# A change to a kernel

A Trainium2 kernel in raw Bass. Each change is traced through the code before it is run; then its result is given, and at the end why.

## The inputs

From the reference program:

~~~python
D_MODEL = 1024
BATCH = 1
SEQ = 256
DEPTH = 2
CHUNK = 64
LEFT_CHUNKS = 8
BAND = (LEFT_CHUNKS + 1) * CHUNK
HEAD_DIM = 64
N_HEADS_A = 8
N_HEADS_C = 8
WIDTH_A = N_HEADS_A * HEAD_DIM
WIDTH_C = N_HEADS_C * HEAD_DIM
POOL_WINDOWS = (2, 4, 8, 16)
N_POOL_GROUPS = 4
POOL_GROUP_DIM = 128
WIDTH_B = N_POOL_GROUPS * POOL_GROUP_DIM
REL_CLIP = 128
N_REL = 2 * REL_CLIP + 1
N_BRANCHES = 3
D_FF = 2816
Q_BLOCK = 128
N_MOD = 9
EPS = 1e-6
NEG_INF = -1e30
SPLIT_SIZES = (WIDTH_A, WIDTH_A, WIDTH_A, WIDTH_B, WIDTH_C, WIDTH_C, WIDTH_C, N_HEADS_C, N_BRANCHES * D_MODEL)
D_IN = sum(SPLIT_SIZES)
SPLIT_POINTS = tuple(int(p) for p in np.cumsum(SPLIT_SIZES)[:-1])
HEADS_PER_GROUP = 8
DILATION_GROUPS = ((128, 1), (512, 4), (2048, 16))
N_GROUPS = len(DILATION_GROUPS)
N_ATTN_HEADS = N_GROUPS * HEADS_PER_GROUP
QKV_WIDTH = N_ATTN_HEADS * HEAD_DIM
ATTN_OUT = HEADS_PER_GROUP * HEAD_DIM
CONV_WIDTH = D_MODEL
CONV_K = 3
NUM_BUCKETS = 32
MAX_DISTANCE = 2048
BLOCK = 128
def setup_inputs(seed=0):
    out = dict(first_inputs(seed))
    for name, value in second_inputs(seed + 1).items():
        if name != "x":
            out[name + "_2"] = value
    return out
def setup_inputs(seed=0):
    import zlib
    import numpy as np
    out = dict(_drawn_inputs(seed))
    spreads = {}
    factors = {'qk_gain': 7.405, 'pool_scale': 3.37}
    for name, (base, spread) in spreads.items():
        noise = np.random.default_rng([zlib.crc32(name.encode()), seed]).standard_normal(out[name].shape)
        drawn = base * np.exp(spread * noise) if base else spread * noise
        out[name] = __import__('jax').numpy.asarray(drawn.astype(out[name].dtype))
    for name, factor in factors.items():
        out[name] = (out[name] * factor).astype(out[name].dtype)
    return out
~~~

## The kernel

This version passes the check below. Parts that the changes do not touch are left out, as marked.

~~~python
from contextlib import ExitStack
import numpy as np
import concourse.bass as bass
from concourse import mybir
F32 = mybir.dt.float32
F32R = mybir.dt.float32r
ALU = mybir.AluOpType
ACT = mybir.ActivationFunctionType
AX_X = mybir.AxisListType.X
P = 128
D = 1024
S = 256
TT = S // P
DEPTH = 2
D_FF = 2816
HEAD = 64
GROUPS2 = 3
REL = 257
TAB = 384
EPS = 1e-6
NEG = -1e30
POOL_W = (2, 4, 8, 16)
SLOTS = 4
RAW = 4
STAGES = [("f", ("a", "b")[layer // 2], "f")[sub] for layer in range(4) for sub in range(3)]
UNITS = {"f": 33, "a": 36, "b": 48}
BLOCKS = (512, 256, 512, 512, 512, 512)
LAST = len(BLOCKS) - 1
SIDE = 1
PARTS = tuple(c // 256 for c in BLOCKS)
def ffn_units():
    gate, up, down, n = [], [], [], 0
    for i, parts in enumerate(PARTS):
        gate.append(n)
        up.append(n + parts)
        n += 2 * parts
        if i:
            down.append(n)
            n += PARTS[i - 1]
    down.append(n)
    return gate, up, down
GATE, UP, DOWN = ffn_units()
FIRST_COL = tuple(sum(BLOCKS[:i]) for i in range(len(BLOCKS)))
A_Q, A_K, A_V, B_U, C_Q, C_K, C_V, F_LIN, G_LIN = 0, 512, 1024, 1536, 2048, 2560, 3072, 3584, 3592
COLS_A = [("u", B_U), ("gb", G_LIN + D), ("gb", G_LIN + D + 512), ("q", A_Q), ("k", A_K), ("wb", None),
          ("q", C_Q), ("k", C_K), ("v", A_V), ("v", C_V),
          ("g", G_LIN), ("g", G_LIN + 512), ("g", G_LIN + 2 * D), ("g", G_LIN + 2 * D + 512)]
G_A, WA, WC, WO_A = 20, 28, 30, 32
WB = 10
TAKEN_A = [(0, 0), (1, 0), (0, 1), (1, 1), (2, 0), (2, 1), (8, 0), (8, 1), (9, 0), (9, 1),
           (10, 0), (10, 1), (11, 0), (11, 1), (12, 0), (12, 1), (13, 0), (13, 1)]
SUM_HEAD = 3
BANK_A = {0: 0, 1: 2, 2: 0, 3: 2, 4: 0, 6: 2, 7: 0, 8: 2, 9: 0, 10: 0, 11: 0, 12: 0, 13: 0}
PART_A = [0, 1, 2, 3, 4, 6, 7, 8, 9, 10, 11, 12, 13]
QK_A = (3, 4, 6, 7)
QKV2 = 1536
CONV2 = 3 * QKV2
BLOCKS_B = [("gc", CONV2 + 3 * D), ("gc", CONV2 + 3 * D + 512)] + [("v", 2 * QKV2 + 512 * i) for i in range(3)]
CHUNKS_B = ([(n, CONV2 + o + 256 * i) for i in range(4) for n, o in (("cc", D), ("ch", 2 * D))]
            + [("cb", CONV2 + 256 * i) for i in range(4)]
            + [("q", 256 * i) for i in range(6)] + [("k", QKV2 + 256 * i) for i in range(6)])
WCONV, G_B, WATTN, WO_B = 22, 38, 42, 44
TAKEN_B = [(0, 0), (1, 0), (0, 1), (1, 1), (2, 0), (2, 1), (3, 0), (3, 1), (4, 0), (4, 1),
           (5, 0), (5, 1), (6, 0), (6, 1)]
BANK_B = {0: 0, 1: 2, 2: 0, 3: 2, 4: 0, 5: 0, 6: 0}
def chunk_unit(j):
    return 10 + j if j < 12 else 14 + j
HEADS = {"a": 16, "b": 8}
TURNS = {"a": 1, "b": 3}
TURN_STEP, VALUE_STEP = {"a": 2, "b": 1}, {"a": 3, "b": 2}
HALVES_AT = {"f": ((4, 7), (10, 12), (15, 17), (20, 22), (24, 26), (28, 30)),
             "a": ((4, 5), (7, 9), (11, 13), (15, 17), (20, 22), (24, 26)),
             "b": ((4, 5), (8, 10), (14, 16), (26, 28), (30, 32), (34, 36))}
# ... lines 74 to 80 stand in the diff
class Signal:
    def __init__(self, sem, per, start=0):
        self.sem, self.start = sem, start
        self.base = [start + sum(per[k] for k in STAGES[:s]) for s in range(len(STAGES) + 1)]
    def at(self, s, k):
        return self.base[s] + k
def build(nc, t, out):
    ctx = ExitStack()
    with ctx:
        def sb(name, shape, dt=F32):
            return ctx.enter_context(nc.sbuf_tensor(name, shape, dt))
        def ps(name, shape):
            return ctx.enter_context(nc.psum_tensor(name, shape, F32))
        def signal(name, f=0, a=0, b=0, start=0):
            return Signal(ctx.enter_context(nc.semaphore(name)), {"f": f, "a": a, "b": b}, start)
        proj_at = -(-nc.sbuf_base // 32) * 32
        proj = sb("proj", [P, 32, S])
        w_extra = nc.alloc_sbuf_tensor_at("w_extra", [P, 2, 2, 2048], F32R, offset=proj_at)
        x = sb("x", [P, TT, D])
        h = sb("h", [P, 8, 2, S], F32R)
        work = sb("work", [P, TT, D])
        raw = sb("raw", [P, RAW, 2048])
        w_both_at = -(-nc.sbuf_base // 32) * 32
        w_both = sb("w_both", [P, SLOTS, 2, 2048], F32R)
        first_w = nc.alloc_sbuf_tensor_at("first_w", [P, 4, 8, 512], F32, offset=w_both_at)
        ada_sum = sb("ada_sum", [P, 512])
        y_at = -(-nc.sbuf_base // 32) * 32
        y = sb("y", [P, 8, 2, S], F32R)
        probs_odd = nc.alloc_sbuf_tensor_at("probs_odd", [P, 1152], F32, offset=y_at + 4 * 2 * S * 4)
        logits_odd = nc.alloc_sbuf_tensor_at("logits_odd", [P, 768], F32, offset=y_at + (4 * 2 * S + 1152) * 4)
        scale_all = sb("scale_all", [P, D])
        shift_all = sb("shift_all", [P, D])
        gate_all = sb("gate_all", [P, D])
        tok = sb("tok", [P, TT, 1536])
        temp = sb("temp", [P, 1152])
        probs_t = sb("probs_t", [P, 1152])
        bias_at = -(-nc.sbuf_base // 32) * 32
        bias_t = sb("bias_t", [P, 2, 768])
        ada_in_bias = nc.alloc_sbuf_tensor_at("ada_in_bias", [P, 2, 512], F32R, offset=bias_at)
        ada_in_y = nc.alloc_sbuf_tensor_at("ada_in_y", [P, 2, 512], F32R, offset=y_at + 4 * 2 * S * 4)
        moved_in_bias = nc.alloc_sbuf_tensor_at("moved_in_bias", [P, 512], F32, offset=bias_at + 4 * 512)
        moved_in_y = nc.alloc_sbuf_tensor_at("moved_in_y", [P, 512], F32, offset=y_at + 4 * 2 * S * 4 + 4 * 512)
        const = sb("const", [P, CONSTS])
        params = sb("params", [P, PARAMS])
        seed = sb("seed", [P, 512])
        c_act = sb("c_act", [P, 2, 8])
        squares = sb("squares", [P, TT, 2])
        norms = sb("norms", [P, 3, TT])
        var, root, rstd = norms[:, 0, :], norms[:, 1, :], norms[:, 2, :]
        ones_r = sb("ones_r", [P, 1], F32R)
        head_sq = sb("head_sq", [P, TT, 8])
        head_root = sb("head_root", [P, TT, 8])
        head_rstd = sb("head_rstd", [P, TT, 8])
        eps = sb("eps", [P, 2])
        cum_both = nc.alloc_sbuf_tensor_at("cum_both", [P, S], F32R, offset=bias_at + 4 * S)
        f_raw = bias_t[:, 1, 2 * S:2 * S + 64].rearrange("p (k n) -> p k n", k=8)
        f_val = bias_t[0:8, 1, S:2 * S]
        f_abs = bias_t[0:8, 1, 2 * S:3 * S]
        logf = bias_t[:, 0, 2 * S:3 * S].rearrange("p (t n) -> p t n", t=TT)
# ... lines 140 to 244 left out
        ada_folded = signal("ada_folded", 6, 0, 6)
        mod_ready = signal("mod_ready", 6, 6, 6, 2)
        gain_landed = signal("gain_landed", 16, 16, 16, 16)
        x_ready = signal("x_ready", 4, 4, 4)
        squares_ready = signal("squares_ready", 4, 4, 4)
        var_ready = signal("var_ready", 2, 2, 2)
        root_ready = signal("root_ready", 2, 2, 2)
        normed = signal("normed", 4, 8, 8)
        h_turned = signal("h_turned", 4, 8, 8)
        h_high_ready = signal("h_high_ready", 4, 8, 8)
        h_ready = signal("h_ready", 4, 8, 8)
        chain = signal("chain")
        silu_ready = signal("silu_ready", 12)
        hidden_ready = signal("hidden_ready", 12)
        hidden_turned = signal("hidden_turned", 12)
        hidden_high = signal("hidden_high", 12)
        hidden_split = signal("hidden_split", 12)
        taken = signal("taken", 0, 18, 14)
        side_landed = signal("side_landed", 0, 48, 0)
        pool_d_done = signal("pool_d_done", 0, 1, 0)
        pool_d_ready = signal("pool_d_ready", 0, 4, 0)
        pool_y_done = signal("pool_y_done", 0, 1, 0)
        pool_high = signal("pool_high", 0, 4, 0)
        pool_ready = signal("pool_ready", 0, 4, 0)
        head_squared = signal("head_squared", 0, 8, 0)
        head_summed = signal("head_summed", 0, 8, 0)
        head_rooted = signal("head_rooted", 0, 8, 0)
        head_normed = signal("head_normed", 0, 8, 0)
        head_turned = signal("head_turned", 0, 8, 0)
        qk_ready = signal("qk_ready", 0, 8, 12)
        f_split = signal("f_split", 0, 2, 0)
        f_done = signal("f_done", 0, 1, 0)
        f_ready = signal("f_ready", 0, 1, 0)
        f_abs_ready = signal("f_abs_ready", 0, 1, 0)
        logf_turned = signal("logf_turned", 0, 1, 0)
        logf_ready = signal("logf_ready", 0, 1, 0)
        cum_high = signal("cum_high", 0, 1, 0)
        pick_ready = signal("pick_ready")
        ones_ready = signal("ones_ready")
        step_act = signal("step_act", 0, 2, 0)
        cum_done = signal("cum_done", 0, 2, 0)
        cum_ready = signal("cum_ready", 0, 3, 0)
        copied_c = signal("copied_c", 0, 0, 4)
        conv_in = signal("conv_in", 0, 0, 4)
        conv_ready = signal("conv_ready", 0, 0, 4)
        conv_times = signal("conv_times", 0, 0, 4)
        conv_high = signal("conv_high", 0, 0, 4)
        conv_split = signal("conv_split", 0, 0, 4)
        heads = {"a": 16, "b": 8}
        scores_done = signal("scores_done", 0, 32, 32)
        odd_added = signal("odd_added", 0, 0, 8)
        logits_ready = signal("logits_ready", 0, 32, 16)
        exp_ready = signal("exp_ready", 0, 32, 16)
        probs_ready = signal("probs_ready", 0, 32, 16)
        turned_done = signal("turned_done", 0, 16, 24)
        turned_ready = signal("turned_ready", 0, 16, 24)
        out_done = signal("out_done", 0, 8, 4)
        y_high_ready = signal("y_high_ready", 0, 8, 4)
        y_ready = signal("y_ready", 0, 8, 4)
        bias_landed = [signal(f"bias_landed{i}", 0, 64, 64) for i in range(2)]
        gates_ready = signal("gates_ready", 0, 2, 1)
        acc_taken = signal("acc_taken", 0, 12, 8)
        table_stored = signal("table_stored")
        rows_landed = signal("rows_landed")
        const_landed = signal("const_landed")
        x_landed = signal("x_landed")
        table_landed = signal("table_landed")
        first_landed = [[signal(f"first_landed{q}_{part}") for part in range(2)] for q in range(4)]
        first_shift = signal("first_shift")
        bias_row_landed = signal("bias_row_landed")
        zeros_ready = signal("zeros_ready")
        params_turned = signal("params_turned")
        params_ready = signal("params_ready")
        c_ready = signal("c_ready")
        c_spread = signal("c_spread")
        first_part = signal("first_part")
        first_done = signal("first_done")
        table_ready = signal("table_ready")
        tables_stored = signal("tables_stored")
        result_ready = signal("result_ready")
        result_stored = signal("result_stored")
        ada_cols = [t["w_ada_all"].rearrange("l (k p) n -> l p k n", p=P)[i] for i in range(4)]
        cols4 = lambda a: a.rearrange("(e k p) n -> e p k n", p=P, k=4)
        cols8 = lambda a: a.rearrange("(k p) n -> p k n", p=P)
        rows2 = lambda a: a.rearrange("(c k p) n -> c p k n", p=P, k=2)
        table_store = nc.dram_tensor("table_store", (40, P, TAB), F32, kind="Internal").ap()
        table_rows = bass.AP(tensor=table_store.tensor, offset=P - 1,
                             ap=[[P * TAB, 40], [TAB - 1, P], [1, S]])
        table_groups = [bass.AP(tensor=table_store.tensor, offset=P - 1 + (20 * half + 8) * P * TAB,
                                ap=[[P * TAB, 4], [TAB - 1, P], [4 * P * TAB, 3], [1, S]]) for half in range(2)]
        tables = nc.dram_tensor("tables", (40, TAB), F32, kind="Internal").ap()
        block = ctx.enter_context(nc.Block())
        def unit_source(s, k):
            if s == 0:
                k = {1: 2, 2: 1}.get(k, k)
            layer, l = s // 3, (s // 3) % 2
            if STAGES[s] == "f":
                i = 0 if s % 3 == 0 else 1
                for n in range(len(BLOCKS)):
                    c0, c = FIRST_COL[n], BLOCKS[n]
                    if n == SIDE and GATE[n] <= k <= UP[n]:
                        return cols4(t["ffn_side_all"][layer, i])[k - GATE[n]], 4
                    for name, first in (("ffn_gate_all", GATE[n]), ("ffn_up_all", UP[n])):
                        if first <= k < first + PARTS[n]:
                            return cols4(t[name][layer, i][:, c0:c0 + c])[k - first], 4
                    if DOWN[n] <= k < DOWN[n] + PARTS[n]:
                        a = t["ffn_down_all"][layer, i][c0:c0 + c, :]
                        return rows2(a)[k - DOWN[n]], 2
            if STAGES[s] == "a":
                if k < WA:
                    name, c0 = COLS_A[k // 2]
                    if name == "wb":
                        return rows2(t["w_branch"][l, 1])[k - WB], 2
                    return cols4(t["w_in"][l][:, c0:c0 + 512])[k % 2], 4
                if k < WC:
                    return rows2(t["w_branch"][l, 0])[k - WA], 2
                if k < WO_A:
                    return rows2(t["w_branch"][l, 2])[k - WC], 2
                return rows2(t["w_out"][l])[k - WO_A], 2
            w_in = t["w_in_2"][l]
            if k < 10:
                c0 = BLOCKS_B[k // 2][1]
                return cols4(w_in[:, c0:c0 + 512])[k % 2], 4
            if k < WCONV or 26 <= k < G_B:
                c0 = CHUNKS_B[k - 10 if k < WCONV else k - 14][1]
# ... lines 370 to 387 left out
        for s, kind in enumerate(STAGES):
            for k in range(UNITS[kind]):
                items.append(("unit", s, k, 0))
                items.extend(("half", s, p, part) for p in range(len(ada_pairs(s))) for part in range(2)
                             if HALVES_AT[kind][p][part] == k)
        for m, item in enumerate(items):
            item_of[item] = m
        def raw_of(*item):
            m = item_of[item]
            return raw[:, m % RAW, :], raw_landed[m % RAW].sem, 16 * (m // RAW + 1)
        FIRST_AT = (0, D, 512, D + 512)
        first_bias = [gate_all[0:1, 0:512], temp[0:1, 0:512], gate_all[0:1, 512:1024], temp[0:1, 512:1024]]
        def first_acc(q):
            return acc[:, 512 * q:512 * q + 512]
        @block.sync
        def _(sp):
            def wait_free(m):
                if m < RAW:
                    return
                what, s, k, part = items[m - RAW]
                if what == "unit":
                    sp.wait_ge(low_ready.sem, first_unit[s] + k + 1)
                else:
                    sp.wait_ge(ada_part.sem, ada_part.at(s, 8 * k + 4 * part + 4))
            def load(m):
                what, s, k, part = items[m]
                wait_free(m)
                if what == "unit":
                    src, split = unit_source(s, k)
                else:
                    name, layer, c0 = ada_pairs(s)[k]
                    src, split = ada_cols[layer][:, 4 * part:4 * part + 4, c0:c0 + 512], 4
                    if part == 0:
                        if (s, k) == (0, 0):
                            sp.wait_ge(zeros_ready.sem, 2)
                        else:
                            sp.wait_ge(ada_part.sem, ada_part.at(s, 8 * k - 7))
                        sp.dma_start(seed[0:1, :], t["bias_ada"][layer:layer + 1, c0:c0 + 512]
                                     ).then_inc(seed_landed.sem, 16)
                sp.dma_start(raw[:, m % RAW, :].rearrange("p (k n) -> p k n", k=split), src
                             ).then_inc(raw_landed[m % RAW].sem, 16)
            def load_gain(s):
                sp.wait_ge(normed.sem, normed.at(s, 4))
                sp.dma_start(scale_all[:, :], t["gains"][s + 1, :].partition_broadcast(P)).then_inc(gain_landed.sem, 16)
            sp.dma_start(tok_f[0:PARAMS, 2048:2048 + P], t["rows"]).then_inc(rows_landed.sem, 16)
            sp.dma_start(const[:, :], t["const"]).then_inc(const_landed.sem, 16)
            def first_load(q):
                for part in range(2):
                    c0 = FIRST_AT[q]
                    sp.dma_start(first_w[:, q, 4 * part:4 * part + 4],
                                 ada_cols[0][:, 4 * part:4 * part + 4, c0:c0 + 512]
                                 ).then_inc(first_landed[q][part].sem, 16)
            first_load(0)
            first_load(1)
            sp.dma_start(x[:, :, :], t["x"].rearrange("b (t p) n -> p (b t) n", p=P)).then_inc(x_landed.sem, 16)
            load(0)
            load(1)
            first_load(2)
            first_load(3)
            for m, (what, s, k, part) in enumerate(items):
                if m >= 2:
# ... lines 449 to 458 stand in the diff
            for tt in range(TT):
                sp.wait_ge(result_ready.sem, 2 * tt + 2)
                sp.dma_start(out[0, P * tt:P * tt + P, :], work[:, tt, :]).then_inc(result_stored.sem, 16)
            sp.wait_ge(result_stored.sem, 32)
        @block.scalar
        def _(act):
            activate = nc.scalar.activation
            def high(s, k):
                if k >= UNITS[STAGES[s]]:
                    s, k = s + 1, k - UNITS[STAGES[s]]
                if s > 11:
                    return
                n = first_unit[s] + k
                src, landed, count = raw_of("unit", s, k, 0)
                act.wait_ge(landed, count)
                if unit_before[n] is not None:
                    act.wait_ge(used.sem, unit_before[n] + 1)
                elif s and k < 2 and STAGES[s - 1] == "f":
                    wait_used(s - 1, 1)
                elif s and k < 2:
                    act.wait_ge(scores_done.sem, scores_done.at(s, 0))
                    if k:
                        act.wait_ge(acc_taken.sem, acc_taken.at(s, 0))
                elif k >= 2:
                    act.wait_ge(first_done.sem, 2 if k < 4 else 4)
                activate(halves_of[n][0], src, ACT.Copy).then_inc(high_ready.sem, 1)
                for p in splits_behind(s, k):
                    if STAGES[s] == "b" and p == 4:
                        wait_used(s, WCONV + 3)
                    act.wait_ge(ada_used.sem, ada_used.at(s, p))
                    act.wait_ge(ada_part.sem, ada_part.at(s, 8 * p + 8))
                    if folded(s):
                        activate(fold_places(s, p)[3], ada_sum[64:P, :], ACT.Copy).then_inc(ada_moved.sem, 1)
                    else:
                        activate(ada_pieces(s, p)[0], ada_sum[:, :], ACT.Copy).then_inc(ada_high_ready.sem, 1)
                if folded(s):
                    for p in splits_behind(s, k, 2):
                        act.wait_ge(ada_folded.sem, ada_folded.at(s, split_number(s, p)))
                        activate(fold_places(s, p)[0], ada_sum[0:64, :], ACT.Copy).then_inc(ada_high_ready.sem, 1)
            def wait_used(s, k):
                act.wait_ge(used.sem, used.at(s, k + 1))
            def modulate(s, k):
                p = ADA_AT[STAGES[s]].get(k)
                if p is None or p >= len(ada_pairs(s)) or ada_pairs(s)[p][0] == "scale":
                    return
                dst = gate_all if ada_pairs(s)[p][0] == "gate" else shift_all
                act.wait_ge(ada_used.sem, ada_used.at(s, p + 1))
                activate(dst[:, 512 * (p % 2):512 * (p % 2) + 512], ada_bank(s, p), ACT.Copy
                         ).then_inc(mod_ready.sem, 1)
            def square(s, tt, half):
                if s:
                    act.wait_ge(x_ready.sem, x_ready.at(s - 1, 2 * tt + half + 1))
                else:
                    act.wait_ge(x_landed.sem, 16)
                activate(half_of(work, tt, half), half_of(x, tt, half), ACT.Square,
                         accum_out=squares[:, tt, half:half + 1]).then_inc(squares_ready.sem, 1)
            def norm(s, tt):
                square(s, tt, 0)
                square(s, tt, 1)
                act.wait_ge(squares_ready.sem, squares_ready.at(s, 2 * tt + 2))
                act.wait_ge(var_ready.sem, var_ready.at(s, tt + 1))
                activate(root[:, tt:tt + 1], squares[:, tt, 1:2], ACT.Sqrt, scale=1.0 / D,
# ... lines 521 to 542 left out
                    high(s, 3)
                norm(s, 1)
            def ffn(s):
                def silu(n, tt):
                    if tt == 0:
                        act.wait_ge(part_done.sem, part_done.at(s, gate_count(n)))
                    elif n == SIDE:
                        wait_used(s, UP[n])
                    else:
                        wait_used(s, UP[n] - 1 if s or n else 2)
                    if n:
                        act.wait_ge(hidden_ready.sem, hidden_ready.at(s, 2 * (n - 1) + tt + 1))
                    activate(silu_at(tt, BLOCKS[n]), bank[tt][:, 0:BLOCKS[n]], ACT.Silu).then_inc(silu_ready.sem, 1)
                def high_of_hidden(n, tt):
                    act.wait_ge(hidden_turned.sem, hidden_turned.at(s, 2 * n + tt + 1))
                    if n >= 2:
                        wait_used(s, DOWN[n - 2] + PARTS[n - 2] - 1)
                    c = BLOCKS[n]
                    first = 4 * (n % 2)
                    activate(y_high[:, first:first + c // P, tokens(tt)], fours(bank[2 + tt][:, 0:c]), ACT.Copy
                             ).then_inc(hidden_high.sem, 1)
                silu(0, 0)
                if s:
                    for half in range(2):
                        high_of_h(s, 1, half)
                high(s, 4)
                silu(0, 1)
                high(s, 5)
                high_of_hidden(0, 0)
                high(s, 6)
                high(s, 7)
                for n in range(1, LAST + 1):
                    for k in range(GATE[n], UP[n]):
                        if k == GATE[n]:
                            if n == 1:
                                high_of_hidden(0, 1)
                            else:
                                high_of_hidden(n - 1, 0)
                                high_of_hidden(n - 1, 1)
                        if k == UP[n] - 1 and n != SIDE:
                            silu(n, 0)
                            silu(n, 1)
                        high(s, k + 4)
                    if n == SIDE:
                        silu(n, 0)
                        silu(n, 1)
                    for k in range(UP[n], DOWN[n - 1] + (PARTS[n - 1] if n < LAST else 0)):
                        modulate(s, k)
                        high(s, k + 4)
                high_of_hidden(LAST, 0)
                high_of_hidden(LAST, 1)
                early(s)
            def evacuate(s, j, tt, table, dst, func=ACT.Copy):
                activate(dst, bank[(BANK_A if STAGES[s] == "a" else BANK_B)[j] + tt][:, :], func
                         ).then_inc(taken.sem, 1)
            def bias_load(s, i):
                src = table_groups[i // 4][i % 4] if STAGES[s] == "b" else table_rows[(s // 3) % 2 * 20 + i]
                dst = bias_t[:, i % 2, :]
# ... lines 601 to 607 stand in the diff
                for half, logits in enumerate(logit_places(STAGES[s], i)):
                    c = 2 * (i % 2) + half
                    act.wait_ge(logits_ready.sem, logits_ready.at(s, 2 * i + half + 1))
                    activate(logits, logits, ACT.Exp, bias=neg_top[:, c:c + 1], accum_out=total[:, c:c + 1]
                             ).then_inc(exp_ready.sem, 1)
                if i + 2 < 8:
                    bias_load(s, i + 2)
            def sigmoid(s, k):
                g = proj_f[:, 4096 + 2048 * k:6144 + 2048 * k]
                act.wait_ge(taken.sem, taken.at(s + 1, 0))
                activate(g, g, ACT.Sigmoid).then_inc(gates_ready.sem, 1)
            def attention(s, copy_gate, gates_from):
                kind = STAGES[s]
                wide, turns, count = {"a": P, "b": 3 * P}[kind], TURNS[kind], HEADS[kind]
                def out_pair(tile):
                    act.wait_ge(out_done.sem, out_done.at(s, tile + 1))
                    activate(y_high[:, tile, :], small[:, S:2 * S], ACT.Copy).then_inc(y_high_ready.sem, 1)
                for i in range(count + TURN_STEP[kind] + 1):
                    pair_at = i - VALUE_STEP[kind] - 1
                    if pair_at >= 0 and pair_at % 2 == 0:
                        out_pair(pair_at // 2)
                    m = i - TURN_STEP[kind]
                    if 0 <= m < count:
                        for part in range(turns):
                            n = turns * m + part
                            w = 3 * wide // turns
                            act.wait_ge(turned_done.sem, turned_done.at(s, n + 1))
                            activate(turned_place(kind, m)[:, w * part:w * part + w], turned[n % 2][:, 0:w], ACT.Copy
                                     ).then_inc(turned_ready.sem, 1)
                    if i < count and (kind, i) != ("b", 0):
                        exps(s, i)
                    if (kind, i) == ("a", count + 1):
                        sigmoid(s, 0)
                    if i % 4 == 3 and i < count:
                        copy_gate(i // 4, 0)
                    if i % 2 == 0 and 0 < i <= count:
                        if i % 4 == 0:
                            copy_gate(i // 4 - 1, 1)
                        high(s, gates_from + i // 2 - 1 + 4)
            def end_of_mixer(s, first_out):
                high(s, first_out + 2)
                for half in range(2):
                    high_of_h(s, 0, half, 4)
                high(s, first_out + 3)
                early(s)
                for half in range(2):
                    high_of_h(s, 1, half, 4)
            def mixer_a(s):
                l = (s // 3) % 2
                u = lambda tt: tok[:, tt, 512:1024]
                def squares_of_heads(i, tt):
                    j = QK_A[i]
                    if tt == 0:
                        act.wait_ge(part_done.sem, part_done.at(s, PART_A.index(j) + 1))
                    else:
                        wait_used(s, 2 * j + 1)
                    if i:
                        act.wait_ge(head_summed.sem, head_summed.at(s, 2 * (i - 1) + tt + 1))
# ... lines 666 to 859 left out
        def _(dve):
# ... lines 861 to 867 left out
            def low(s, k, with_sums=True):
                if k >= UNITS[STAGES[s]]:
                    s, k = s + 1, k - UNITS[STAGES[s]]
                if s > 11:
                    return
                n = first_unit[s] + k
                dve.wait_ge(high_ready.sem, n + 1)
                tensor(halves_of[n][1], raw_of("unit", s, k, 0)[0], halves_of[n][0].bitcast(F32), ALU.subtract
                       ).then_inc(low_ready.sem, 1)
                if folded(s):
                    for p in splits_behind(s, k):
                        dve.wait_ge(ada_moved.sem, ada_moved.at(s, split_number(s, p)))
                        tensor(ada_sum[0:64, :], ada_sum[0:64, :], fold_places(s, p)[3], ALU.add
                               ).then_inc(ada_folded.sem, 1)
                    for p in splits_behind(s, k, 2):
                        high_part, low_part, _, _ = fold_places(s, p)
                        dve.wait_ge(ada_high_ready.sem, ada_high_ready.at(s, split_number(s, p)))
                        tensor(low_part, ada_sum[0:64, :], high_part.bitcast(F32), ALU.subtract).then_inc(ada_split.sem, 1)
                else:
                    for p in splits_behind(s, k):
                        high_part, low_part = ada_pieces(s, p)
                        dve.wait_ge(ada_high_ready.sem, ada_high_ready.at(s, split_number(s, p)))
                        tensor(low_part, ada_sum[:, :], high_part.bitcast(F32), ALU.subtract).then_inc(ada_split.sem, 1)
                if with_sums:
                    sums(s, k)
# ... lines 893 to 915 left out
            def scale_ready(s, k):
                p = ADA_AT[STAGES[s]].get(k)
# ... lines 918 to 967 left out
            def begin(s):
                update(s - 1, 0, 0)
                update(s - 1, 0, 1)
                if s < 12 and STAGES[s - 1] != "f":
                    low(s, 1)
                norm(s, 0)
                if s < 12:
                    first = 2 if STAGES[s] == "f" else 1
                    low(s, first)
                    low_of_h(s, 0, 0)
                    low_of_h(s, 0, 1)
                    if first == 1:
                        low(s, 2)
                update(s - 1, 1, 0)
                update(s - 1, 1, 1)
                if s < 12:
                    low(s, 3)
                norm(s, 1)
            def early(s, between=None):
                if s < 11:
                    low(s + 1, 0)
                if between:
                    between()
                if s < 11:
                    if STAGES[s + 1] == "f":
                        low(s + 1, 1)
            def ffn(s):
                def product(n, tt):
                    c = BLOCKS[n]
                    dve.wait_ge(silu_ready.sem, silu_ready.at(s, 2 * n + tt + 1))
                    if n == SIDE:
                        pass
                    elif tt == 0:
                        dve.wait_ge(part_done.sem, part_done.at(s, gate_count(n) + 1))
                    else:
                        wait_used(s, UP[n] + PARTS[n] - 1)
                    tensor(hidden_at(tt, c), silu_at(tt, c), up_bank(n, tt)[:, 0:c], ALU.mult
                           ).then_inc(hidden_ready.sem, 1)
                def low_of_hidden(n, tt):
                    c = BLOCKS[n]
                    dst = slice(4 * (n % 2), 4 * (n % 2) + c // P)
                    dve.wait_ge(hidden_high.sem, hidden_high.at(s, 2 * n + tt + 1))
                    tensor(y_low[:, dst, tokens(tt)], fours(bank[2 + tt][:, 0:c]),
                           y_high[:, dst, tokens(tt)].bitcast(F32), ALU.subtract).then_inc(hidden_split.sem, 1)
                if s:
                    for half in range(2):
                        low_of_h(s, 1, half)
                product(0, 0)
                low(s, 4)
                if s == 0:
                    product(0, 1)
                    low_of_hidden(0, 0)
                    low(s, 5)
                    low(s, 6)
                    low(s, 7, with_sums=False)
                    low_of_hidden(0, 1)
                    sums(s, 7)
                else:
                    low(s, 5)
                    low_of_hidden(0, 0)
                    product(0, 1)
                    low(s, 6)
                    low(s, 7)
                for n in range(1, LAST + 1):
                    for k in range(GATE[n], DOWN[n - 1] + (PARTS[n - 1] if n < LAST else 0)):
                        if k == GATE[n]:
                            if n > 1:
# ... lines 1035 to 1046 stand in the diff
                early(s, lambda: scale_ready(s, DOWN[LAST]))
            def attention(s, gates_from):
                kind = STAGES[s]
                groups, ago, count, values = {"a": 1, "b": GROUPS2}[kind], TURN_STEP[kind], HEADS[kind], VALUE_STEP[kind]
                grouped = lambda a: a.rearrange("p (g n) -> p g n", g=groups)
                def out_pair(tile):
                    dve.wait_ge(y_high_ready.sem, y_high_ready.at(s, tile + 1))
                    tensor(y_low[:, tile, :], small[:, S:2 * S], y_high[:, tile, :].bitcast(F32), ALU.subtract
                           ).then_inc(y_ready.sem, 1)
                def logits(m):
                    forget = m >= 8
                    if m >= 2:
                        dve.wait_ge(turned_done.sem, turned_done.at(s, TURNS[kind] * (m - 1)))
                    if not forget:
                        dve.wait_ge(bias_landed[m % 2].sem, bias_landed[m % 2].at(s, 16 * (m // 2 + 1)))
                    if kind == "a" and not forget:
                        linked(nc.vector.memset(bias_t[0:HEAD, m % 2, 192:256], NEG))
                    for half, (score, logit) in enumerate(zip(score_places(kind, m), logit_places(kind, m))):
                        c = 2 * (m % 2) + half
                        dve.wait_ge(scores_done.sem, scores_done.at(s, 4 * m + 4 if kind == "b" else
                                                                    2 * (m - m % 2) + 4))
                        if forget:
                            bias = causal[:, 128:256] if half == 0 else causal[:, 0:256]
                            linked(fused(out=logit, in0=score, scalar=cum_q[:, half, m - 8:m - 7], in1=bias,
                                         op0=ALU.add, op1=ALU.add))
                        else:
                            bias = grouped(bias_t[:, m % 2, 0:groups * S])
                            if half == 0:
                                bias = bias[:, :, 128:256]
                            if kind == "b" and m % 2:
                                tensor(grouped(logit)[:, 1, :], odd_scores[half], bias[:, 1, :], ALU.add
                                       ).then_inc(odd_added.sem, 1)
                                linked(tensor(grouped(logit)[:, 0:3:2, :], score[:, 0:3:2, :],
                                              bias[:, 0:3:2, :], ALU.add))
                                dve.wait_ge(odd_added.sem, odd_added.at(s, m + half))
                            else:
                                linked(tensor(grouped(logit), score if kind == "b" else grouped(score), bias, ALU.add))
                        nc.vector.tensor_reduce(neg_top[:, c:c + 1], logit, AX_X, ALU.max, negate=True
                                                ).then_inc(logits_ready.sem, 1)
                def normalize(m):
                    for half, logit in enumerate(logit_places(kind, m)):
                        c = 2 * (m % 2) + half
                        dve.wait_ge(exp_ready.sem, exp_ready.at(s, 2 * m + half + 1))
                        linked(nc.vector.reciprocal(share[:, c:c + 1], total[:, c:c + 1]))
                        nc.vector.tensor_scalar(logit, logit, share[:, c:c + 1], None, ALU.mult
                                                ).then_inc(probs_ready.sem, 1)
                def begin_heads():
                    logits(0)
                    if kind == "a":
                        return
                    normalize(0)
                def heads():
                    for i in range(count + ago + 1):
                        pair_at = i - values - 1
                        pair = pair_at // 2 if pair_at >= 0 and pair_at % 2 == 0 else None
                        if kind == "b" and pair is not None:
                            out_pair(pair)
                        if 0 < i < count:
                            logits(i)
# ... lines 1106 to 1111 left out
                        if i % 2 and i <= count + 1:
                            low(s, gates_from + (i - 1) // 2 + 3)
# ... lines 1114 to 1131 left out
            def mixer_a(s):
# ... lines 1133 to 1150 left out
                for k in range(4):
                    low(s, k + 4)
                for k in range(4, G_A):
# ... lines 1154 to 1200 left out
                    if k == 18:
                        low(s, k + 4, with_sums=False)
# ... lines 1203 to 1205 left out
                    else:
                        low(s, k + 4)
# ... lines 1208 to 1215 left out
                low(s, WO_A)
# ... lines 1217 to 1219 left out
                low(s, WO_A + 1)
                low_of_h(s, 0, 0, 4)
                low(s, WO_A + 2)
# ... lines 1223 to 1225 left out
                low(s, WO_A + 3)
                low(s + 1, 0)
                for half in range(2):
                    low_of_h(s, 1, half, 4)
            def mixer_b(s):
# ... lines 1231 to 1257 left out
                for k in range(4):
                    low(s, k + 4)
# ... lines 1260 to 1262 left out
                for k in range(4, G_B):
# ... lines 1264 to 1276 left out
                    if k < G_B - 1:
                        low(s, k + 4)
# ... lines 1279 to 1285 left out
                low(s, WO_B + 2)
# ... lines 1287 to 1289 left out
                low(s, WO_B + 3)
                low(s + 1, 0)
# ... lines 1292 to 1333 left out
            low(0, 0)
# ... lines 1335 to 1342 left out
            low(0, 1)
# ... lines 1344 to 1347 left out
            low(0, 2)
            low_of_h(0, 0, 1)
            normed_half(0, 1, 1)
            low(0, 3)
# ... lines 1352 to 1358 left out
        def _(pe):
# ... lines 1360 to 1415 left out
            def ada(s, k):
                p = ADA_AT[STAGES[s]].get(k)
# ... lines 1418 to 1426 left out
                if STAGES[s] == "f":
                    block_now = max(n for n in range(LAST + 1) if GATE[n] < k)
# ... lines 1429 to 1454 left out
            def ffn(s):
                def gate(n, tt, part):
                    if n and part == 0:
# ... lines 1458 to 1461 left out
                        if tt == 1:
                            mod_wait(s, sum(k < GATE[n] for k in ADA_AT["f"]))
                    k = GATE[n] + part if s or n else 2 * part
# ... lines 1465 to 1481 left out
                def down(n, part, tt, halves=(0, 1)):
# ... lines 1483 to 1485 left out
                    row_unit(s, DOWN[n] + part, tt, y, (first, first + 1), start=n == 0 and part == 0,
                             last=n == LAST and part == PARTS[n] - 1, halves=halves)
# ... lines 1488 to 1522 left out
                for n in range(1, LAST + 1):
# ... lines 1524 to 1532 left out
                    if n == LAST:
# ... lines 1534 to 1540 left out
                down(LAST - 1, 0, 0)
                turn_hidden(LAST, 0)
                down(LAST - 1, 1, 0)
                turn_hidden(LAST, 1)
                down(LAST, 0, 0)
                ada(s, DOWN[LAST])
                down(LAST, 1, 0)
                down(LAST - 1, 0, 1)
                down(LAST - 1, 1, 1)
                down(LAST, 0, 1)
                turn_next(s)
                down(LAST, 1, 1)
# ... lines 1553 to 1673 left out
            def mixer_a(s):
                def block(j, part, tt, fresh=False, first_row=0, end=None):
                    if part == 0 and j in (6, 7, 8, 9):
                        pe.wait_ge(qk_ready.sem, qk_ready.at(s, 2 * (j - 6) + tt + 1))
                    elif part == 0 and j >= 2:
                        before = {2: 0, 3: 1, 4: 2}.get(j, j - 1)
# ... lines 1680 to 1946 left out
~~~

## The check

Each version is built for the chip and then run in the instruction-level simulator with its race detector on. The run must end, and the outputs must be finite and agree with the reference within bounds. A version can fail by a data race, a semaphore race, a deadlock, NaN or inf, wrong values, a read of memory that it has not written, or a refusal by the build. The simulator fills memory that was never written with NaN and refuses most reads of bytes that still belong to an earlier tile.

## Change 1, to the kernel above

~~~diff
--- before.py
+++ after.py
@@ -74,7 +74,8 @@
 ADA_AT = {"f": {7: 0, 12: 1, 17: 2, 22: 3, 27: 4, 31: 5},
           "a": {4: 0, 8: 1, 12: 2, 16: 3, 19: 4, 29: 5},
           "b": {5: 0, 9: 1, 15: 2, 28: 3, 32: 4, 36: 5}}
-TABLES_IN = (0, 3)
+TABLES_AT = {0: {12: 0, 21: 4}, 2: {12: 20, 21: 24}, 3: {12: 8, 21: 12}, 5: {12: 16, 21: 28}, 6: {12: 32, 21: 36}}
+TABLES_BEFORE = {1: 2, 4: 4, 7: 7, 10: 10}
 SPLIT = {"f": (0, 1, 2, 3, 4, 5), "a": (1, 2, 3), "b": (0, 1, 2, 3, 4, 5)}
 QKG, POOLS, CONVW, CVEC, PARAMS = 0, 8, 16, 64, 80
 ID, UPTO, ONES, CAUSAL, CONSTS = 0, 128, 256, 384, 640
@@ -449,10 +450,10 @@
                     load(m)
                 if what == "unit" and k == 10 and s < 12:
                     load_gain(s)
-                if what == "unit" and s in TABLES_IN and k in (12, 15, 18, 21, 24):
+                if what == "unit" and k in TABLES_AT.get(s, ()):
                     if s == 0 and k == 12:
                         sp.wait_ge(tables_stored.sem, 64)
-                    first_table = 20 * (s // 3) + 4 * (k // 3 - 4)
+                    first_table = TABLES_AT[s][k]
                     sp.dma_start(table_store[first_table:first_table + 4],
                                  tables[first_table:first_table + 4].unsqueeze(1).to_broadcast([4, P, TAB])
                                  ).then_inc(table_stored.sem, 16)
@@ -601,7 +602,7 @@
                 dst = dst.rearrange("p (g n) -> p g n", g=3) if STAGES[s] == "b" else dst[:, 0:S]
                 act.dma_start(dst, src).then_inc(bias_landed[i % 2].sem, 16)
             def first_biases(s):
-                act.wait_ge(table_stored.sem, 160 if STAGES[s] == "b" else 80 * ((s // 3) % 2 + 1))
+                act.wait_ge(table_stored.sem, 16 * TABLES_BEFORE[s])
                 for i in range(2):
                     bias_load(s, i)
             def exps(s, i):
@@ -1035,12 +1036,12 @@
                                 low_of_hidden(n - 1, 0)
                             if s or n > 1:
                                 low_of_hidden(n - 1, 1)
-                            if s in TABLES_IN and n == LAST:
+                            if s in TABLES_AT and n == LAST:
                                 sums(s, k + 3)
                         if k == DOWN[n - 1] - 1:
                             product(n, 0)
                             product(n, 1)
-                        low(s, k + 4, with_sums=s not in TABLES_IN or k + 1 != GATE[LAST])
+                        low(s, k + 4, with_sums=s not in TABLES_AT or k + 1 != GATE[LAST])
                         scale_ready(s, k)
                 low_of_hidden(LAST, 0)
                 low_of_hidden(LAST, 1)
~~~

### Trace

1. The diff, in order.
- `TABLES_IN` becomes `TABLES_AT`, a map from stage and unit to first table, plus `TABLES_BEFORE = {1: 2, 4: 4, 7: 7, 10: 10}`.
- Sync queue: the DRAM `tables` to `table_store` broadcast stores now sit at k 12 and 21 of stages 0, 2, 3, 5 and 6. Each adds 16 to `table_stored`.
- ACT `first_biases`: the threshold on `table_stored` becomes `16 * TABLES_BEFORE[s]`.
- DVE `ffn`: the deferral of one `sums` call now applies to stages 0, 2, 3, 5 and 6 instead of 0 and 3.

2. Stages and coverage. `STAGES` gives f a f, f a f, f b f, f b f, so "a" is stages 1 and 4 and "b" is stages 7 and 10. The stores in issue order are: #1 = 0..3, #2 = 4..7 (stage 0); #3 = 20..23, #4 = 24..27 (stage 2); #5 = 8..11, #6 = 12..15 (stage 3); #7 = 16..19, #8 = 28..31 (stage 5); #9 = 32..35, #10 = 36..39 (stage 6). All 40 tables are written once, and all keys lie below 33 units. Coverage closes.

3. Is the source `tables` complete for the later stages? `sp.wait_ge(tables_stored.sem, 64)` runs at s == 0, k == 12, before store #1. The sync engine issues every later store after passing that wait. This closes for all ten.

4. Stage 1. `table_rows[(s // 3) % 2 * 20 + i]` reads tables 0..7 for i in 0..7, because `exps` loads biases only while `i + 2 < 8`. The wait is `16 * 2 = 32`, which needs #1 and #2. Could #3 contribute? Store #3 follows `load` of stage 2 unit 12. That load's `wait_free` looks back four items, to a stage 2 item, whose `low_ready` or `ada_part` comes after the engines have left stage 1. The ACT attention of stage 1, with its bias loads, precedes that. Only #1 and #2 can meet 32, so this one closes.

5. Stage 4. `table_rows` reads tables 20..27, which are #3 and #4. The wait is `table_stored >= 64`. Which stores are already issued by then? Store #5 is issued in the sync loop right after the load of stage 3 unit 12, and #6 after unit 21. ACT runs `ffn(3)` before the attention of stage 4. It executes `high(3, 13)` and `high(3, 22)`, each waiting in `raw_of` for a load that sync issues after the corresponding store. Unless the left-out call of `first_biases` is placed unusually early, #5 and #6 are already on the queue when ACT reaches this wait.

6. What can meet 64? Stage 1's wait proved #1 and #2, worth 32. The other 32 may come from #3 and #4, or from #3 and #5, or from #5 and #6, or from partial counts of all four. The semaphore can reach 96 before the wait. Does queue order exclude the wrong mixes? The Trainium skill's DMA page says completion is not FIFO per issuing engine, and that two DMAs in flight sharing one semaphore let a later one's early increments fill the count. No printed sync line waits on `table_stored` between #4 and #5.

7. Does some other printed wait order #3 and #4 ahead of #5? The `raw_landed` waits concern other DMAs, which are split over four semaphores by `m % RAW`. A later load's landing is not counted on `table_stored`. `wait_free` waits on `low_ready` and `ada_part`, which descend from loads and not from the stores. Nothing printed closes it. The old code had no such mix. At stage 1 the threshold was 80 with five stores issued, and at stages 4, 7 and 10 it was 160 with all ten. Each wait asked for everything issued so far.

8. Stage 7. `table_groups[half]` starts at table `20 * half + 8` with three groups four tables apart, so half 0 reads 8..19 and half 1 reads 28..39. `src = table_groups[i // 4][i % 4]` is used for i = 0..7, so stage 7 needs #5 to #10. The wait is `16 * 7 = 112`, while stages 5 and 6 have already issued all ten, worth 160. Two points follow. First, 112 can be met without #7, since #8 to #10 also count, the same shape as step 6. Second, for i = 4..7 the source is 28..39, written by #8, #9 and #10.

9. Does a later wait cover i >= 4? `exps` calls `bias_load(s, i + 2)`, and the printed body of `bias_load` holds no wait on `table_stored`. The diff shows the only printed wait, in `first_biases`. The next one, 160, belongs to stage 10. So reads of tables 28..39 at stage 7 are not ordered after their stores by any printed wait on `table_stored`: perhaps a DRAM data race, later than step 6.

10. Stage 10 waits for 160, all ten stores. That closes.

11. The `sums` hunk. From `PARTS` = (2, 1, 2, 2, 2, 2), `GATE[LAST]` is 25, 27 is `UP[LAST]` and 29 is `DOWN[4]`. At k = 24, `low(s, 28, with_sums=False)` skips the sums of unit 28. At k = 25, `sums(s, 28)` runs after `low_of_hidden(4, 0)` and `low_of_hidden(4, 1)`, and before `low(s, 29)`. The call is made exactly once per stage, under the same condition on both lines.

12. Could the deferral deadlock in stages 2, 5 and 6? The deferred call follows `low_of_hidden`, which waits on ACT's `high_of_hidden(4, ...)`. ACT makes these at k == 25, before `high(s, 29)`, and they wait on PE's hidden transposes. The sync engine would need `ada_part` of unit 28's half only for an item four places on. The body of `sums`, the PE loop and `folded` are left out, so the point cannot be closed fully; no printed line forms a cycle.

13. Weighing. The earliest fault is stage 4's wait at 64, with six stores issued on one semaphore and only two of the four outstanding ones wanted. Different increments can meet it on every schedule, whatever the actual timing. Stage 7 repeats the ambiguity at 112. In practice the stores finish long before, so values would likely be right; the failure is one for the race detector. The forecast is a semaphore race, with a data race as the runner-up.

Verdict before the run: it fails with a semaphore race (chance of passing: 8 in 100).

### Result

The version failed with a semaphore race.

~~~text
SemaphoreRace: Activation (I-2665) waits for semaphore $177 table_stored >= 64, which can be met by SP (I-323) (incremented it to 48), SP (I-354) (incremented it to 64) and also by SP (I-429) (incremented it to 80), SP (I-460) (incremented it to 96): on hardware the wait may pass after either.
~~~

## Trying a fix

Steps 5 and 6 found it: SP's I-323 and I-354 (to 48, 64) are stores #3 and #4, I-429 and I-460 (to 80, 96) #5 and #6, all free to meet stage 4's 64. The wait must count all six; stage 7, by steps 8 and 9, all ten.

~~~diff
--- before.py
+++ after.py
@@ -76,5 +76,5 @@
           "b": {5: 0, 9: 1, 15: 2, 28: 3, 32: 4, 36: 5}}
 TABLES_AT = {0: {12: 0, 21: 4}, 2: {12: 20, 21: 24}, 3: {12: 8, 21: 12}, 5: {12: 16, 21: 28}, 6: {12: 32, 21: 36}}
-TABLES_BEFORE = {1: 2, 4: 4, 7: 7, 10: 10}
+TABLES_BEFORE = {1: 2, 4: 6, 7: 10, 10: 10}
 SPLIT = {"f": (0, 1, 2, 3, 4, 5), "a": (1, 2, 3), "b": (0, 1, 2, 3, 4, 5)}
 QKG, POOLS, CONVW, CVEC, PARAMS = 0, 8, 16, 64, 80
~~~

Stage 4 waits for 96 and stage 7 for 160, everything issued by then. Store #7 needs stage 5 low parts, hence ACT's later highs, so it is ordered after stage 4's wait. ACT's highs of units 22 in stages 3 and 6 follow stores #6 and #10, so neither wait should deadlock if it is made in the mixer. The left-out call place and the deferred sums in stages 2, 5 and 6 remain small risks. Chance of passing: 88 in 100.

The patched version passed the check.

The check passed, so 96 and 160 are met without a race and the deferred `sums` did not deadlock; the version was not run on a chip. The patch cures the fault but over-orders stage 4, which now also waits for tables 8 to 15, unread there. "The wait must count all six" is too strong: a semaphore per storing stage could also separate them. The call of `first_biases` is not printed, so the try's argument against a deadlock rested on an assumed place; the passing run shows only that no deadlock arose in the simulator.

## Why change 1 failed

Between DMA stores that add 16 each, as here, an increment that a wait leaves uncounted is safe only if ordered after the wait or after the counted increments. By the Trainium skill's DMA page, completion is not FIFO per issuing engine, so issue order gives neither. Before the change each threshold meant everything issued. On a chip the failing version was not run; stale tables at stage 4 are unlikely there.

The trace in hindsight. Steps 5 to 7 decided it. Step 5 leaned on the left-out call of `first_biases`; the message settles that doubt for stage 4.

Neither run shows whether step 9's data race at stage 7 is real: the failing run stopped at stage 4, and the patched version's wait for 160 there covers every table that stage 7 reads, tables 28 to 39 included. The ambiguity of step 8 at 112 was likewise not reported and is gone with the same number. Step 12's deadlock doubt is settled for the simulator, since the patched version keeps the deferral and ran to the end.

To carry over. When DMA stores on one shared semaphore are spread over later stages, check at each wait whether its threshold equals every increment that may already be issued. Where it is less, a later store that is ordered neither after the wait nor after the counted increments can meet it. Raise the threshold to that total, give each batch its own semaphore, or order the later stores after the wait or after the completion of the counted ones.
